# A change to a kernel

A Trainium2 kernel in Tile for eight cores. Each change is traced through the code before it is run; then its result is given, and at the end why.

## The inputs

From the reference program:

~~~python
D_MODEL = 1024
BATCH = 1
SEQ = 512
DEPTH = 2
CHUNK = 64
N_META = 16
BLOCK_Q = 128
N_PAD = BLOCK_Q - N_META
N_MIXERS = 2
D_FF = 2816
RMS_EPS = 1e-6
NEG_INF = -1e30
DA_HEADS = 8
DA_HEAD_DIM = D_MODEL // DA_HEADS // 2
DA_V_DIM = 2 * DA_HEAD_DIM
DA_QK_WIDTH = DA_HEADS * 2 * DA_HEAD_DIM
DA_IN_WIDTH = 2 * DA_QK_WIDTH + DA_HEADS * DA_V_DIM
GLA_HEADS = 4
GLA_KEY_WIDTH = D_MODEL // 2
GLA_VAL_WIDTH = D_MODEL
GLA_DK = GLA_KEY_WIDTH // GLA_HEADS
GLA_DV = GLA_VAL_WIDTH // GLA_HEADS
GLA_GATE_RANK = 16
GLA_GATE_NORM = 16.0
GLA_IN_WIDTH = 2 * GLA_KEY_WIDTH + 2 * GLA_VAL_WIDTH + GLA_GATE_RANK
N_A = (DEPTH + 1) // 2
N_B = DEPTH // 2
kernel_name = "hybrid_diffattn_gla_macaron"
_drawn_inputs = setup_float32
def setup_float32(seed: int = 0) -> dict:
    key = jax.random.key(0)
    ks = jax.random.split(key, 24)
    nrm = lambda k, shape, fan_in: jax.random.normal(k, shape, jnp.float32) * fan_in ** -0.5
    gain = lambda k, shape: 1.0 + 0.02 * jax.random.normal(k, shape, jnp.float32)
    return {
        "x": jax.random.normal(ks[0], (BATCH, SEQ, D_MODEL), jnp.float32),
        "meta": jax.random.normal(ks[1], (N_META, D_MODEL), jnp.float32),
        "ffn1_norm": gain(ks[2], (DEPTH, D_MODEL)),
        "ffn1_w_in": nrm(ks[3], (DEPTH, D_MODEL, 2 * D_FF), D_MODEL),
        "ffn1_w_out": nrm(ks[4], (DEPTH, D_FF, D_MODEL), D_FF),
        "mix_norm": gain(ks[5], (DEPTH, D_MODEL)),
        "ffn2_norm": gain(ks[6], (DEPTH, D_MODEL)),
        "ffn2_w_in": nrm(ks[7], (DEPTH, D_MODEL, 2 * D_FF), D_MODEL),
        "ffn2_w_out": nrm(ks[8], (DEPTH, D_FF, D_MODEL), D_FF),
        "da_w_in": nrm(ks[9], (N_A, D_MODEL, DA_IN_WIDTH), D_MODEL),
        "da_lambda": 0.1 * jax.random.normal(ks[10], (N_A, 4, DA_HEAD_DIM), jnp.float32),
        "da_subln": gain(ks[11], (N_A, DA_V_DIM)),
        "da_w_out": nrm(ks[12], (N_A, DA_HEADS * DA_V_DIM, D_MODEL), DA_HEADS * DA_V_DIM),
        "gla_w_in": nrm(ks[13], (N_B, D_MODEL, GLA_IN_WIDTH), D_MODEL),
        "gla_w_gate2": nrm(ks[14], (N_B, GLA_GATE_RANK, GLA_KEY_WIDTH), GLA_GATE_RANK),
        "gla_b_gate2": 0.1 * jax.random.normal(ks[15], (N_B, GLA_KEY_WIDTH), jnp.float32),
        "gla_norm": gain(ks[16], (N_B, GLA_DV)),
        "gla_w_out": nrm(ks[17], (N_B, GLA_VAL_WIDTH, D_MODEL), GLA_VAL_WIDTH),
        "final_norm": gain(ks[18], (D_MODEL,)),
    }
def setup_float32(seed=0):
    import zlib
    import numpy as np
    out = dict(_drawn_inputs(seed))
    spreads = {}
    factors = {'ffn1_norm': 3.421,
     'ffn2_norm': 5.683,
     'da_subln': 3.152,
     'gla_b_gate2': 2.676,
     'gla_norm': 6.579,
     'final_norm': 2.907}
    for name, (base, spread) in spreads.items():
        noise = np.random.default_rng([zlib.crc32(name.encode()), seed]).standard_normal(out[name].shape)
        drawn = base * np.exp(spread * noise) if base else spread * noise
        out[name] = __import__('jax').numpy.asarray(drawn.astype(out[name].dtype))
    for name, factor in factors.items():
        out[name] = (out[name] * factor).astype(out[name].dtype)
    return out
def setup_inputs():
    return {k: jnp.asarray(v).astype(jnp.bfloat16) for k, v in setup_float32(0).items()}
~~~

## The kernel

This version passes the check below. Parts that the changes do not touch are left out, as marked.

~~~python
from concourse import mybir
import concourse.bass as bass
from concourse.masks import make_identity
BF = mybir.dt.bfloat16
F32 = mybir.dt.float32
ACT = mybir.ActivationFunctionType
ALU = mybir.AluOpType
AX = mybir.AxisListType
ENG = mybir.EngineType
GROUPS = [list(range(8))]
# ... lines 11 to 17 stand in the diff
        "ffn1_w_out": (None, CORES, None),
        "ffn2_w_out": (None, CORES, None),
        "da_w_out": (None, CORES, None),
        "gla_w_out": (None, CORES, None),
# ... lines 22 to 24 left out
class Kernel:
    def __init__(self, tc, ins, outs):
        self.tc, self.nc, self.ins, self.out = tc, tc.nc, ins, outs[0]
    def bank(self, cols=512, dt=F32):
        return self.ps.tile([128, cols], dt, name="bk", tag="bk")
    def constants(self):
# ... lines 31 to 36 stand in the diff
        nc.gpsimd.memset(self.suf[:], 1.0 / 16.0)
        nc.gpsimd.affine_select(
            out=self.suf[:], in_=self.suf[:], compare_op=ALU.is_gt, fill=0.0, base=0,
# ... lines 40 to 47 stand in the diff
        nc.vector.memset(self.ind[64:128, 1:2], 1.0 / 16.0)
        self.mq = c.tile([128, 128], BF, name="mq")
        nc.vector.memset(self.mq[:], 0.0)
        self.mk = c.tile([128, 64], BF, name="mk")
# ... lines 52 to 55 left out
    def gains(self):
        nc, c, ins = self.nc, self.cp, self.ins
        pid = self.pid
        rows = c.tile([64, 128], BF, name="grows")
        nc.vector.memset(rows[:], 0.0)
        view = lambda a: a.rearrange("(k p) -> k p", p=128)
        self.gi = {}
        at = 0
        for l in range(2):
            for nm in ("ffn1_norm", "mix_norm", "ffn2_norm"):
                nc.scalar.dma_start(out=rows[at : at + 8, :], in_=view(ins[nm][l, :]))
                self.gi[nm, l] = at
                at += 8
        nc.scalar.dma_start(out=rows[at : at + 8, :], in_=view(ins["final_norm"][:]))
        self.gi["final", 0] = at
        at += 8
        nc.scalar.dma_start(out=rows[at : at + 1, :], in_=ins["da_subln"][0:1, :])
        gview = ins["gla_norm"][0:1, :]
        nc.sync.dma_start(out=rows[at + 1 : at + 2, :], in_=gview[:, bass.ds((pid % 2) * 128, 128)])
        gp = self.bank(128, BF)
        nc.tensor.transpose(gp[:, 0:64], rows[:], self.ident[0:64, 0:64])
        self.g = c.tile([128, 64], F32, name="gains")
        nc.vector.tensor_scalar(out=self.g[:, 0:56], in0=gp[:, 0:56], scalar1=32.0, scalar2=None, op0=ALU.mult)
        nc.vector.tensor_scalar(
            out=self.g[:, 56:57], in0=gp[:, 56:57], scalar1=(1.0 - LAM_INIT) * 128.0**0.5, scalar2=None, op0=ALU.mult
        )
        nc.vector.tensor_scalar(out=self.g[:, 57:58], in0=gp[:, 57:58], scalar1=16.0, scalar2=None, op0=ALU.mult)
        self.g_sub, self.g_gla = self.g[:, 56:57], self.g[:, 57:58]
# ... lines 84 to 90 stand in the diff
        nc.vector.tensor_reduce(out=s[:], in_=pr[:], axis=AX.X, op=ALU.add)
        e = c.tile([128, 2], F32, name="lexp")
        nc.scalar.activation(e[:], s[:], ACT.Exp)
        self.lamt = c.tile([128, 1], F32, name="lamt")
        nc.vector.tensor_tensor(out=self.lamt[:], in0=e[:, 0:1], in1=e[:, 1:2], op=ALU.subtract)
        nc.vector.tensor_scalar(out=self.lamt[:], in0=self.lamt[:], scalar1=LAM_INIT, scalar2=None, op0=ALU.add)
    def load_weights(self):
        nc, w, ins, pid = self.nc, self.wp, self.ins, self.pid
        self.wi, self.wo = {}, {}
        def ffn(nm, l):
            wi = w.tile([128, 8, 2, HC], BF, name=f"{nm}wi{l}")
            src = ins[nm + "_w_in"][l].rearrange("(k p) (t h) -> p k t h", p=128, t=2)
            for kk in (0, 4):
                for t in range(2):
                    nc.sync.dma_start(out=wi[:, kk : kk + 4, t, :], in_=src[:, kk : kk + 4, t, bass.ds(pid * HC, HC)])
            wo = w.tile([128, 3, D], BF, name=f"{nm}wo{l}")
            so = ins[nm + "_w_out"][l]
            nc.sync.dma_start(out=wo[:, 0:2, :], in_=so[0:256, :].rearrange("(k p) d -> p k d", p=128))
# ... lines 109 to 114 stand in the diff
            nc.sync.dma_start(out=wq[:, :, t, :], in_=src[:, :, t, bass.ds(pid * 128, 128)])
        dwo = w.tile([128, D], BF, name="dawo")
        nc.sync.dma_start(out=dwo[:], in_=ins["da_w_out"][0])
        self.daw, self.dawo = wq, dwo
        ffn("ffn2", 0)
        ffn("ffn1", 1)
        gw = w.tile([128, 8, 640 + 16], BF, name="glaw")
        src = ins["gla_w_in"][0].rearrange("(k p) h -> p k h", p=128)
        head, own, oth = pid // 2, pid, pid + 1 - (pid % 2) * 2
        for at, n, frm in (
            (0, 128, 2048 + own * 128),
            (128, 128, head * 128),
            (256, 128, 512 + head * 128),
            (384, 128, 1024 + own * 128),
            (512, 128, 1024 + oth * 128),
        ):
            nc.sync.dma_start(out=gw[:, :, at : at + n], in_=src[:, :, bass.ds(frm, n)])
        nc.sync.dma_start(out=gw[:, :, 640:656], in_=src[:, :, 3072:3088])
        gwo = w.tile([128, D], BF, name="glawo")
        nc.sync.dma_start(out=gwo[:], in_=ins["gla_w_out"][0])
        wg = w.tile([17, 128], BF, name="wg2")
        nc.sync.dma_start(out=wg[0:16, :], in_=ins["gla_w_gate2"][0])
        nc.sync.dma_start(out=wg[16:17, :], in_=ins["gla_b_gate2"][0:1, :])
# ... lines 138 to 180 stand in the diff
        self.hn[p] = every
# ... lines 182 to 188 stand in the diff
        return d
# ... lines 190 to 206 stand in the diff
        w = nx // 8
# ... lines 208 to 272 stand in the diff
            nc.vector.tensor_scalar(
                out=mdst.rearrange("p (r f) -> p r f", r=8), in0=src[:, :, 0:m], scalar1=s, scalar2=None, op0=ALU.mult
            )
    def tokens(self, p):
        x0, nx, m = PIECES[p]
        res = [(0, 16)] if m else []
        return res + [(1 + x0 // 128 + j, 128) for j in range(nx // 128)]
    def da_setup(self):
        nc, c = self.nc, self.cp
        self.qx = c.tile([128, 512], BF, name="qx")
        self.kx = c.tile([128, 512], BF, name="kx")
        self.qm = c.tile([128, 128], BF, name="qm")
        nc.gpsimd.memset(self.qm[:], 0.0)
        self.km = c.tile([128, 16], BF, name="km")
        self.v = c.tile([128, 5, 128], BF, name="vv")
        self.vx = c.tile([128, 512], BF, name="vx")
        self.vm = c.tile([128, 128], BF, name="vm")
        nc.gpsimd.memset(self.vm[:], 0.0)
        self.ab = []
        for b in range(5):
            t = c.tile([128, b * 128 + 128], BF, name=f"ab{b}")
            nc.gpsimd.memset(t[:, b * 128 :], 0.0)
            self.ab.append(t)
    def da(self, p, y):
        nc = self.nc
        x0, nx, m = PIECES[p]
        N, n = 8 * self.w[p], self.w[p]
# ... lines 300 to 310 stand in the diff
            nk = 128 * b
            tot = nk + 16
            segs = [(0, tot)] if tot <= 512 else [(0, 512), (512, 16)]
            lrs = self.sp.tile([128, 2], F32, name="lrs", tag="lrs")
            ps_ = []
            for mp in range(2):
                h = slice(64 * mp, 64 * mp + 64)
                qq = self.qm[h, :] if b == 0 else self.qx[h, (b - 1) * 128 : b * 128]
                banks = [self.bank() for _ in segs]
                if b:
                    nc.tensor.matmul(banks[0][:, 0:nk], lhsT=qq, rhs=self.kx[h, 0:nk], start=True, stop=False, skip_group_check=True)
                    nc.tensor.matmul(
                        banks[0][:, nk - 64 : nk], lhsT=self.mq[h, :], rhs=self.mk[h, :], start=False, stop=True, skip_group_check=True
# ... lines 324 to 326 left out
                nm = self.sp.tile([128, 2], F32, name="nmx", tag="nmx")
                for i, (o, wd) in enumerate(segs):
                    nc.vector.tensor_reduce(out=nm[:, i : i + 1], in_=banks[i][:, 0:wd], axis=AX.X, op=ALU.max, negate=True)
                if len(segs) == 2:
                    nc.vector.tensor_tensor(out=nm[:, 0:1], in0=nm[:, 0:1], in1=nm[:, 1:2], op=ALU.min)
                pt = self.sp.tile([128, 528], BF, name="pt", tag=f"pt{mp}")
                ls = self.sp.tile([128, 2], F32, name="ls", tag="ls")
                for i, (o, wd) in enumerate(segs):
                    nc.scalar.activation(
                        pt[:, o : o + wd], banks[i][:, 0:wd], ACT.Exp, bias=nm[:, 0:1], accum_out=ls[:, i : i + 1]
                    )
                if len(segs) == 2:
                    nc.vector.tensor_tensor(out=ls[:, 0:1], in0=ls[:, 0:1], in1=ls[:, 1:2], op=ALU.add)
                nc.vector.reciprocal(lrs[:, mp : mp + 1], ls[:, 0:1])
                ps_.append(pt)
            nc.vector.tensor_tensor(out=lrs[:, 1:2], in0=lrs[:, 1:2], in1=self.lamt[:], op=ALU.mult)
            nc.vector.tensor_scalar(out=ps_[1][:, 0:tot], in0=ps_[1][:, 0:tot], scalar1=lrs[:, 1:2], scalar2=None, op0=ALU.mult)
            nc.vector.scalar_tensor_tensor(
# ... lines 345 to 356 stand in the diff
            nc.tensor.transpose(vb[:, i * 128 : (i + 1) * 128], src, self.ident[:])
        nb = len(blocks)
        nc.scalar.copy(self.v[:, blocks[0] : blocks[0] + nb, :], vb[:, 0 : nb * 128].rearrange("p (b v) -> p b v", b=nb))
        o = self.bank()
        off = {}
        at = 0
        for b in blocks:
            if b:
                off[b] = at
# ... lines 366 to 372 stand in the diff
            aT = self.sp.tile([128, 640], BF, name="aT", tag="aT")
            nc.vector.tensor_copy(aT[:, 0 : (b + 1) * 128], tp[:, 0 : (b + 1) * 128])
            qn = 128 if b else 16
            for j in range(b + 1):
                vt = j + 1 if j < b else 0
                nc.tensor.matmul(
# ... lines 379 to 401 stand in the diff
        if m:
            mv = lambda t: t[:, nx:N].rearrange("p (r f) -> p r f", r=8)
            nc.vector.scalar_tensor_tensor(out=onv[:, :, 0:m], in0=mv(o), scalar=gain, in1=mv(rs), op0=ALU.mult, op1=ALU.mult)
        return on
    def gla_setup(self):
        nc, c = self.nc, self.cp
        self.S = c.tile([128, 256], F32, name="S")
        self.glr = c.tile([17, 528], BF, name="glr")
        nc.gpsimd.memset(self.glr[:], 1.0)
        self.gq = c.tile([128, 528], BF, name="gq")
        self.kvx = c.tile([128, 3, 512], BF, name="kvx")
        self.kvm = c.tile([128, 3, 128], BF, name="kvm")
        nc.gpsimd.memset(self.kvm[:], 0.0)
    def gla(self, p, y):
        nc = self.nc
        x0, nx, m = PIECES[p]
# ... lines 418 to 469 stand in the diff
            dc = self.sp.tile([128, 2], F32, name="dc", tag="dc")
            nc.scalar.activation(dc[:, 0 : len(chunks)], gs[:, 128 : 128 + len(chunks)], ACT.Exp)
            kd = self.sp.tile([128, 128], BF, name="kd", tag="kd")
# ... lines 473 to 560 stand in the diff
~~~

## The check

Each version is built for the chip and then run in the instruction-level simulator with its race detector on. The run must end, and the outputs must be finite and agree with the reference within bounds. A version can fail by a data race, a semaphore race, a deadlock, NaN or inf, wrong values, a read of memory that it has not written, or a refusal by the build. The simulator fills memory that was never written with NaN and refuses most reads of bytes that still belong to an earlier tile. Tile gives a tile its slot at its first write; tiles of one tag take their slots in the order in which the code first writes them, while other ready work may be reordered; a deadlock over slots is found when the kernel is built. The race detector takes semaphore waits and drains, with what follows from them, as order. Queue order serves between TensorE's matmuls and transposes, except in the row-tile case below; on another engine it does not order a compute instruction's write after an earlier compute instruction's read, whatever the distance. It also counts as data races, when nothing orders them, two engines on one PSUM bank and 32-partition quadrant, reads included; two matmuls from different row tiles of one tiling mode into one bank and quadrant; and two Pool instructions in which different Q7 cores both read or both write the same 16 partitions, the cores being counted from each operand's start partition. A wait on an engine's compute instruction covers its earlier compute instructions. Most reads of SBUF or PSUM bytes last written under another tensor's name are refused, padding included.

## Change 1, to the kernel above

~~~diff
--- before.py
+++ after.py
@@ -11,7 +11,7 @@
 CORES = ("core_a", "core_b", "hbm")
 EPS = 1e-6
 D, NT, FF, HC = 1024, 8, 2816, 352
-PIECES = [(0, 256, 2), (256, 256, 0)]
+PIECES = [(0, 128, 2), (128, 128, 0), (256, 128, 0), (384, 128, 0)]
 LAM_INIT = 0.2
 def input_shard_spec():
     return {
@@ -31,6 +31,8 @@
         nc, c = self.nc, self.cp
         self.ident = c.tile([128, 128], BF, name="ident")
         make_identity(nc, self.ident[:])
+        self.ident32 = c.tile([128, 128], F32, name="ident32")
+        make_identity(nc, self.ident32[:])
         self.ones = c.tile([128, 128], BF, name="ones")
         nc.vector.memset(self.ones[:], 1.0)
         self.suf = c.tile([128, 128], BF, name="suf")
@@ -40,8 +42,12 @@
             pattern=[[-1, 128]], channel_multiplier=1,
         )
         nc.gpsimd.memset(self.suf[64:128, 0:64], 0.0)
-        self.mhalf = c.tile([128, 1], F32, name="mhalf")
+        self.mhalf = c.tile([128, 3], F32, name="mhalf")
         nc.vector.memset(self.mhalf[:], -0.5)
+        for nm, v in (("epsD", D * EPS), ("epsA", 128 * EPS), ("epsG", 256 * EPS)):
+            t = c.tile([128, 1], F32, name=nm)
+            nc.vector.memset(t[:], v)
+            setattr(self, nm, t)
         self.ind = c.tile([128, 2], BF, name="ind")
         nc.vector.memset(self.ind[:], 0.0)
         nc.vector.memset(self.ind[0:64, 0:1], 1.0 / 16.0)
@@ -84,7 +90,7 @@
     def lam(self):
         nc, c = self.nc, self.cp
         lp = c.tile([128, 4, 64], BF, name="lp")
-        nc.scalar.dma_start(out=lp[:], in_=self.ins["da_lambda"][0:1].rearrange("a b c -> a (b c)").partition_broadcast(128) if False else self.ins["da_lambda"][0].partition_broadcast(128))
+        nc.scalar.dma_start(out=lp[:], in_=self.ins["da_lambda"][0].partition_broadcast(128))
         pr = c.tile([128, 2, 64], F32, name="lpr")
         nc.vector.tensor_tensor(out=pr[:], in0=lp[:, 0::2, :], in1=lp[:, 1::2, :], op=ALU.mult)
         s = c.tile([128, 2], F32, name="lsum")
@@ -109,6 +115,7 @@
             nc.sync.dma_start(out=wo[0:96, 2, :], in_=so[256:352, :])
             self.wi[nm, l], self.wo[nm, l] = wi, wo
         ffn("ffn1", 0)
+        self.load_own()
         wq = w.tile([128, 8, 3, 128], BF, name="daw")
         src = ins["da_w_in"][0].rearrange("(k p) (t h) -> p k t h", p=128, t=3)
         for t in range(3):
@@ -138,43 +145,80 @@
         self.gw, self.gwo, self.wg = gw, gwo, wg
         ffn("ffn2", 1)
     def load_x(self):
-        nc, c = self.nc, self.cp
+        nc = self.nc
+        self.xt = []
+        for p, (x0, nx, m) in enumerate(PIECES):
+            t = self.io.tile([128, D], BF, name=f"xt{p}", tag=f"xt{p}", offset=2048 * p)
+            nc.scalar.dma_start(out=t[:], in_=self.ins["x"][0, x0 : x0 + nx, :])
+            self.xt.append(t)
+            if p == 0:
+                self.xm = self.io.tile([16, D], BF, name="xm", tag="xm", offset=8192)
+                nc.scalar.dma_start(out=self.xm[:], in_=self.ins["meta"][:, :])
+    def load_own(self):
+        nc = self.nc
         self.xin = []
         for i, (x0, nx, m) in enumerate(PIECES):
             w = nx // 8
-            t = self.io.tile([m + w, D], BF, name=f"xin{i}", tag=f"xin{i}", offset=2048 * i)
+            t = self.io.tile([m + w, D], BF, name=f"xin{i}", tag=f"xin{i}", offset=10240 + 2048 * i)
             if m:
                 nc.sync.dma_start(out=t[0:m, :], in_=self.ins["meta"][bass.ds(self.pid * m, m), :])
             nc.sync.dma_start(out=t[m : m + w, :], in_=self.ins["x"][0, bass.ds(self.pid * w + x0, w), :])
             self.xin.append(t)
-    def transpose_x(self, p):
+    def start(self, p):
+        nc = self.nc
+        x0, nx, m = PIECES[p]
+        n = self.w[p]
+        gi = self.gi["ffn1_norm", 0]
+        hn = self.hp.tile([128, 8, 8, n], BF, name="hn", tag=f"hn{p}")
+        parts = [(self.xt[p], 128, m, 16)] + ([(self.xm, 16, 0, m)] if m else [])
+        todo = []
+        for i, (xt, rows, at, cnt) in enumerate(parts):
+            xs = self.io.tile([128, D], BF, name="xs", tag=f"xs{i}{p % 2}", offset=18432 + 2048 * (2 if i else p % 2))
+            v = self.sp.tile([128, 2], F32, name="xv", tag=f"xv{i}")
+            nc.scalar.activation(xs[0:rows, :], xt[0:rows, :], ACT.Square, accum_out=v[0:rows, 0:1])
+            nc.vector.tensor_scalar(out=v[0:rows, 0:1], in0=v[0:rows, 0:1], scalar1=D * EPS, scalar2=None, op0=ALU.add)
+            nc.gpsimd.tensor_tensor(out=v[0:rows, 1:2], in0=v[0:rows, 0:1], in1=self.mhalf[0:rows, 0:1], op=ALU.pow)
+            nc.vector.tensor_scalar(out=xs[0:rows, :], in0=xt[0:rows, :], scalar1=v[0:rows, 1:2], scalar2=None, op0=ALU.mult)
+            todo.append((xs, rows, at, cnt))
+        yield
+        for xs, rows, at, cnt in todo:
+            pt = self.bank(1024, BF)
+            for k in range(8):
+                nc.tensor.transpose(pt[:, k * rows : (k + 1) * rows], xs[0:rows, k * 128 : (k + 1) * 128], self.ident[0:rows, 0:rows])
+            ptv = pt[:, 0 : 8 * rows].rearrange("p (k r f) -> p r k f", k=8, r=8)
+            gb = self.g[:, gi : gi + 4].unsqueeze(1).unsqueeze(3).broadcast_to([128, 8, 4, cnt])
+            nc.vector.tensor_tensor(out=hn[:, :, 0:4, at : at + cnt], in0=ptv[:, :, 0:4, :], in1=gb, op=ALU.mult)
+            for k in range(4, 8):
+                nc.scalar.activation(hn[:, :, k, at : at + cnt], ptv[:, :, k, :], ACT.Copy, scale=self.g[:, gi + k : gi + k + 1])
+        self.hn[p] = hn
+    def own(self, p):
         nc = self.nc
         n = self.w[p]
         pt = self.bank(8 * n, BF)
         for k in range(8):
             nc.tensor.transpose(pt[:, k * n : (k + 1) * n], self.xin[p][:, k * 128 : (k + 1) * 128], self.ident[0:n, 0:n])
         nc.vector.tensor_copy(self.h[p][:], pt[:, 0 : 8 * n].rearrange("p (k n) -> p k n", k=8))
-    def norm_stats(self, p):
-        nc, n = self.nc, self.w[p]
-        sq = self.sp.tile([128, 8, n], BF, name="sq", tag="sq")
-        nc.scalar.activation(sq[:], self.h[p][:], ACT.Square)
-        return sq
-    def norm_apply(self, p, sq, gi, out):
-        nc, n = self.nc, self.w[p]
-        hg = self.sp.tile([128, 8, n], F32, name="hg", tag="hg")
-        g = self.g[:, gi : gi + 8].unsqueeze(2).broadcast_to([128, 8, n])
-        nc.vector.tensor_tensor(out=hg[:], in0=self.h[p][:], in1=g, op=ALU.mult)
-        pm = self.pn.tile([128, 512], F32, name="nm", tag="nm")
-        for k in range(8):
-            nc.tensor.matmul(pm[:, 0:n], lhsT=self.ones[:], rhs=sq[:, k, :], start=k == 0, stop=k == 7)
-        rs = self.sp.tile([128, n], F32, name="rs", tag=f"rs{p}")
-        nc.vector.tensor_scalar(out=rs[:], in0=pm[:, 0:n], scalar1=D * EPS, scalar2=None, op0=ALU.add)
-        nc.gpsimd.tensor_tensor(out=rs[:], in0=rs[:], in1=self.mhalf[:].broadcast_to(list(rs.shape)), op=ALU.pow)
-        nc.vector.tensor_tensor(out=out, in0=hg[:], in1=rs[:].unsqueeze(1).broadcast_to([128, 8, n]), op=ALU.mult)
+    def rsqrt(self, x, out, t, eps_tile, eps):
+        nc = self.nc
+        if self.lnexp:
+            nc.scalar.activation(t, x, ACT.Ln, bias=eps_tile)
+            nc.scalar.activation(out, t, ACT.Exp, scale=-0.5)
+            return
+        i32 = mybir.dt.int32
+        v = self.sp.tile([128, t.shape[-1]], F32, name="nv", tag="nv")
+        u = self.sp.tile([128, t.shape[-1]], F32, name="nu", tag="nu")
+        nc.vector.tensor_scalar(out=v[:], in0=x, scalar1=eps, scalar2=None, op0=ALU.add)
+        nc.vector.tensor_scalar(
+            out=t.bitcast(i32), in0=v[:].bitcast(i32), scalar1=-0.5, scalar2=float(0x5F3759DF), op0=ALU.mult, op1=ALU.add
+        )
+        for i in range(2):
+            nc.vector.scalar_tensor_tensor(out=u[:], in0=t, scalar=-0.5, in1=t, op0=ALU.mult, op1=ALU.mult)
+            nc.vector.tensor_tensor(out=u[:], in0=u[:], in1=v[:], op=ALU.mult)
+            nc.vector.scalar_tensor_tensor(out=out if i else t, in0=u[:], scalar=1.5, in1=t, op0=ALU.add, op1=ALU.mult)
     def gather(self, p, hs):
-        nc, tc, n = self.nc, self.tc, self.w[p]
+        tc, n = self.tc, self.w[p]
         every = self.hp.tile([128, 8, 8, n], BF, name="hn", tag=f"hn{p}")
-        with tc.collective(replica_groups=GROUPS, shared_outs=[every[:]], sems=1) as cc:
+        with tc.collective(replica_groups=GROUPS, shared_outs=[every[:]], sems=1, stream="ag") as cc:
             (s,) = cc.sems
             inc = cc.remote_dma_broadcast_einops(every[:], hs[:], remote_sem=s, repeat="R p k f -> S p R k f")
             cc.wait_inc(s, inc, acquire=[every[:]])
@@ -182,7 +226,7 @@
     def reduce(self, p, y):
         tc, n = self.tc, self.w[p]
         d = self.hp.tile([128, 8, n], BF, name="d", tag=f"d{p}")
-        with tc.collective(replica_groups=GROUPS, shared_outs=[d[:]], shared_ins=[y[:]], sems=1) as cc:
+        with tc.collective(replica_groups=GROUPS, shared_outs=[d[:]], shared_ins=[y[:]], sems=1, stream="rs") as cc:
             (s,) = cc.sems
             inc = cc.remote_dma_broadcast_einops(d[:], y[:], remote_sem=s, reduce="R p S k f -> S p k f", op=ALU.add)
             cc.wait_inc(s, inc, acquire=[d[:]], acquire_for_writing=[y[:]])
@@ -190,17 +234,27 @@
     def post(self, p, y, coef, gi, last):
         nc, n = self.nc, self.w[p]
         d = self.reduce(p, y)
-        yield
+        yield 4.3
         h = self.h[p]
         nc.vector.scalar_tensor_tensor(out=h[:], in0=d[:], scalar=coef, in1=h[:], op0=ALU.mult, op1=ALU.add)
-        sq = self.norm_stats(p)
-        yield
+        sq = self.sp.tile([128, 8, n], BF, name="sq", tag="sq")
+        nc.scalar.activation(sq[:], h[:], ACT.Square)
+        hg = self.sp.tile([128, 8, n], F32, name="hg", tag="hg")
+        g = self.g[:, gi : gi + 8].unsqueeze(2).broadcast_to([128, 8, n])
+        nc.vector.tensor_tensor(out=hg[:], in0=h[:], in1=g, op=ALU.mult)
+        yield 0.9
+        pm = self.pn.tile([128, 512], F32, name="nm", tag="nm")
+        for k in range(8):
+            nc.tensor.matmul(pm[:, 0:n], lhsT=self.ones[:], rhs=sq[:, k, :], start=k == 0, stop=k == 7)
+        rs = self.sp.tile([128, n], F32, name="rs", tag="rs")
+        t = self.sp.tile([128, n], F32, name="rt", tag="rt")
+        self.rsqrt(pm[:, 0:n], rs[:], t[:], self.epsD[:], D * EPS)
         hs = self.sp.tile([128, 8, n], BF, name="hs", tag=f"hs{p}")
-        self.norm_apply(p, sq, gi, hs[:])
-        if not last:
+        nc.vector.tensor_tensor(out=hs[:], in0=hg[:], in1=rs[:].unsqueeze(1).broadcast_to([128, 8, n]), op=ALU.mult)
+        if last:
+            self.emit_out(p, hs)
+        else:
             self.gather(p, hs)
-        else:
-            self.emit_out(p, hs)
     def emit_out(self, p, hs):
         nc, tc = self.nc, self.tc
         x0, nx, m = PIECES[p]
@@ -208,65 +262,85 @@
         pt = self.bank(1024, BF)
         for k in range(8):
             nc.tensor.transpose(pt[0:w, k * 128 : (k + 1) * 128], hs[:, k, m : m + w], self.ident[:])
-        o = self.sp.tile([w, D], BF, name="o", tag=f"o{p}")
+        o = self.sp.tile([w, D], BF, name="o", tag="o")
         nc.vector.tensor_copy(o[:, 0:512], pt[0:w, 0:512])
         nc.scalar.copy(o[:, 512:1024], pt[0:w, 512:1024])
-        every = self.io.tile([w, 8, D], BF, name="oe", tag="oe", offset=0)
-        with tc.collective(replica_groups=GROUPS, shared_outs=[every[:]], sems=1) as cc:
+        every = self.io.tile([w, 8, D], BF, name="oe", tag=f"oe{p % 2}", offset=16384 * (p % 2))
+        with tc.collective(replica_groups=GROUPS, shared_outs=[every[:]], sems=1, stream="ag") as cc:
             (s,) = cc.sems
             inc = cc.remote_dma_broadcast_einops(every[:], o[:], remote_sem=s, repeat="R p f -> S p R f")
             cc.wait_inc(s, inc, acquire=[every[:]])
         nc.sync.dma_start(out=self.out[0, x0 : x0 + nx, :].rearrange("(r p) d -> p r d", r=8), in_=every[:])
-    def proj(self, p, w, M=128):
+    def tick(self, us):
+        self.now += us
+        while self.queue and self.queue[0][0] <= self.now:
+            self.step(self.queue.pop(0))
+    def step(self, item):
+        due, seq, p, g = item
+        d = next(g, None)
+        if d is not None:
+            self.queue.append((max(due, self.now) + d, seq, p, g))
+            self.queue.sort(key=lambda i: i[:2])
+    def drain(self, p=None):
+        while any(p is None or i[2] == p for i in self.queue):
+            item = self.queue.pop(0)
+            self.now = max(self.now, item[0])
+            self.step(item)
+    def push(self, p, g):
+        self.seq += 1
+        self.step((self.now, self.seq, p, g))
+    def proj(self, p, w, M=128, bank=None, at=0):
         nc, N = self.nc, 8 * self.w[p]
-        b = self.bank()
+        b = self.bank() if bank is None else bank
         for k in range(8):
-            nc.tensor.matmul(b[0:M, 0:N], lhsT=w(k), rhs=self.hn[p][:, :, k, :], start=k == 0, stop=k == 7)
+            nc.tensor.matmul(b[0:M, at : at + N], lhsT=w(k), rhs=self.hn[p][:, :, k, :], start=k == 0, stop=k == 7, skip_group_check=True)
         return b
     def out_proj(self, p, y, parts):
         nc, N, n = self.nc, 8 * self.w[p], self.w[p]
-        for m0 in (0, 4):
-            banks = []
-            for m in range(m0, m0 + 4):
-                b = self.bank()
-                banks.append(b)
+        per = 512 // N
+        groups = [list(range(m, min(m + per, 8))) for m in range(0, 8, per)]
+        banks = [self.bank() for _ in groups]
+        for ms, b in zip(groups, banks):
+            for j, m in enumerate(ms):
                 for i, (w, r) in enumerate(parts[:-1]):
-                    nc.tensor.matmul(b[:, 0:N], lhsT=w(m), rhs=r, start=i == 0, stop=False)
-            for m in range(m0, m0 + 4):
-                b = banks[m - m0]
+                    nc.tensor.matmul(b[:, j * N : j * N + N], lhsT=w(m), rhs=r, start=i == 0 and j == 0, stop=False, skip_group_check=True)
+        for q, (ms, b) in enumerate(zip(groups, banks)):
+            for j, m in enumerate(ms):
                 w, r = parts[-1]
-                nc.tensor.matmul(b[:, 0:N], lhsT=w(m), rhs=r, start=len(parts) == 1, stop=True)
-                src = b[:, 0:N].rearrange("p (s f) -> p s f", s=8)
-                if m % 2:
-                    nc.scalar.copy(y[:, :, m, :], src)
-                else:
-                    nc.vector.tensor_copy(y[:, :, m, :], src)
-                yield
+                nc.tensor.matmul(
+                    b[:, j * N : j * N + N], lhsT=w(m), rhs=r, start=len(parts) == 1 and j == 0, stop=True, skip_group_check=True
+                )
+            src = b[:, 0 : len(ms) * N].rearrange("p (j s f) -> p s j f", j=len(ms), s=8)
+            dst = y[:, :, ms[0] : ms[0] + len(ms), :]
+            if q % 2:
+                nc.scalar.copy(dst, src)
+            else:
+                nc.vector.tensor_copy(dst, src)
     def ffn(self, nm, l, p, y):
         nc, N = self.nc, 8 * self.w[p]
         wi, wo = self.wi[nm, l], self.wo[nm, l]
         acts = []
         for i, M in enumerate((128, 128, 96)):
-            g = self.proj(p, lambda k: wi[:, k, 0, i * 128 : i * 128 + M], M)
-            yield
-            u = self.proj(p, lambda k: wi[:, k, 1, i * 128 : i * 128 + M], M)
-            sg = self.sp.tile([128, N], BF, name="sg", tag=f"sg{p}")
-            nc.scalar.activation(sg[0:M, :], g[0:M, 0:N], ACT.Silu)
-            a = self.sp.tile([128, N], BF, name="a", tag=f"act{i}{p}")
-            nc.vector.tensor_tensor(out=a[0:M, :], in0=sg[0:M, :], in1=u[0:M, 0:N], op=ALU.mult)
+            b = self.proj(p, lambda k: wi[:, k, 0, i * 128 : i * 128 + M], M)
+            sg = self.sp.tile([128, N], BF, name="sg", tag="sg")
+            nc.scalar.activation(sg[0:M, :], b[0:M, 0:N], ACT.Silu)
+            self.proj(p, lambda k: wi[:, k, 1, i * 128 : i * 128 + M], M, b, N)
+            a = self.sp.tile([128, N], BF, name="a", tag=f"act{i}")
+            nc.vector.tensor_tensor(out=a[0:M, :], in0=sg[0:M, :], in1=b[0:M, N : 2 * N], op=ALU.mult)
             acts.append(a)
-            yield
+            self.tick(N * 16 * 0.515e-3)
         parts = [
             ((lambda m, i=i, M=M: wo[0:M, i, m * 128 : (m + 1) * 128]), acts[i][0:M, :])
             for i, M in enumerate((128, 128, 96))
         ]
-        yield from self.out_proj(p, y, parts)
+        self.out_proj(p, y, parts)
+        self.now += N * 24 * 0.515e-3
     def split(self, p, b, xdst, mdst, scale=None):
         nc = self.nc
         x0, nx, m = PIECES[p]
         n = self.w[p]
         P = xdst.shape[0]
-        src = b[0:P, 0 : 8 * n].rearrange("p (r f) -> p r f", r=8)
+        src = b[0:P, :].rearrange("p (r f) -> p r f", r=8)
         s = 1.0 if scale is None else scale
         nc.scalar.activation(xdst.rearrange("p (r f) -> p r f", r=8), src[:, :, m:n], ACT.Copy, scale=s)
         if m:
@@ -300,11 +374,12 @@
         W = self.daw
         xs = slice(x0, x0 + nx)
         q = self.proj(p, lambda k: W[:, k, 0, :])
-        yield
-        self.split(p, q, self.qx[:, xs], self.qm[:, 0:16], 0.125)
+        self.split(p, q[:, 0:N], self.qx[:, xs], self.qm[:, 0:16], 0.125)
         kk = self.proj(p, lambda k: W[:, k, 1, :])
-        yield
-        self.split(p, kk, self.kx[:, xs], self.km[:])
+        self.split(p, kk[:, 0:N], self.kx[:, xs], self.km[:])
+        vp = self.proj(p, lambda k: W[:, k, 2, :])
+        self.split(p, vp[:, 0:N], self.vx[:, xs], self.vm[:, 0:16])
+        yield 1.8
         toks = self.tokens(p)
         state = {}
         def scores(b):
@@ -345,12 +420,9 @@
                 out=self.ab[b][:, 0:tot], in0=ps_[0][:, 0:tot], scalar=lrs[:, 0:1], in1=ps_[1][:, 0:tot], op0=ALU.mult, op1=ALU.subtract
             )
         blocks = [t for t, _ in toks]
-        for b in blocks:
+        for b in reversed(blocks):
             scores(b)
-            yield
-        vp = self.proj(p, lambda k: W[:, k, 2, :])
-        self.split(p, vp, self.vx[:, xs], self.vm[:, 0:16])
-        yield
+        yield 0.5
         vb = self.bank(1024, BF)
         for i, t in enumerate(blocks):
             src = self.vm[:] if t == 0 else self.vx[:, (t - 1) * 128 : t * 128]
@@ -366,7 +438,7 @@
                 at += 128
         if m:
             off[0] = at
-        for b in blocks:
+        for b in reversed(blocks):
             tp = self.bank(1024, BF)
             for j in range(b + 1):
                 nc.tensor.transpose(tp[:, j * 128 : (j + 1) * 128], self.ab[b][:, j * 128 : (j + 1) * 128], self.ident[:])
@@ -379,23 +451,24 @@
                     o[:, off[b] : off[b] + qn], lhsT=self.v[:, vt, :], rhs=aT[:, j * 128 : j * 128 + qn],
                     start=j == 0, stop=j == b, skip_group_check=True,
                 )
-            yield
-        sq = self.sp.tile([128, N], BF, name="osq", tag=f"osq{p}")
+        sq = self.sp.tile([128, N], BF, name="osq", tag="osq0")
         nc.scalar.activation(sq[:], o[:, 0:N], ACT.Square)
-        on = self.headnorm(p, [sq], o, self.g_sub, 128 * EPS)
-        yield
-        yield from self.out_proj(p, y, [(lambda mm: self.dawo[:, mm * 128 : (mm + 1) * 128], on[:])])
-    def headnorm(self, p, sqs, o, gain, eps):
+        yield 0.5
+        on = self.headnorm(p, [sq], o, self.g_sub, self.epsA[:])
+        yield 0.1
+        self.out_proj(p, y, [(lambda mm: self.dawo[:, mm * 128 : (mm + 1) * 128], on[:])])
+        yield 0.6
+    def headnorm(self, p, sqs, o, gain, eps_tile):
         nc = self.nc
         x0, nx, m = PIECES[p]
         N, n = 8 * self.w[p], self.w[p]
         sm = self.bank()
-        for i, s in enumerate(sqs):
-            nc.tensor.matmul(sm[:, 0:N], lhsT=self.ones[:], rhs=s[:], start=i == 0, stop=i == len(sqs) - 1)
+        for q, sq in enumerate(sqs):
+            nc.tensor.matmul(sm[:, 0:N], lhsT=self.ones[:], rhs=sq[:], start=q == 0, stop=q == len(sqs) - 1)
+        t = self.sp.tile([128, N], F32, name="ort", tag="ort")
         rs = self.sp.tile([128, N], F32, name="ors", tag="ors")
-        nc.vector.tensor_scalar(out=rs[:], in0=sm[:, 0:N], scalar1=eps, scalar2=None, op0=ALU.add)
-        nc.gpsimd.tensor_tensor(out=rs[:], in0=rs[:], in1=self.mhalf[:].broadcast_to(list(rs.shape)), op=ALU.pow)
-        on = self.sp.tile([128, N], BF, name="on", tag=f"on{p}")
+        self.rsqrt(sm[:, 0:N], rs[:], t[:], eps_tile, None)
+        on = self.sp.tile([128, N], BF, name="on", tag="on")
         onv = on[:].rearrange("p (r f) -> p r f", r=8)
         xv = lambda t: t[:, 0:nx].rearrange("p (r f) -> p r f", r=8)
         nc.vector.scalar_tensor_tensor(out=onv[:, :, m:n], in0=xv(o), scalar=gain, in1=xv(rs), op0=ALU.mult, op1=ALU.mult)
@@ -418,52 +491,47 @@
         N, n = 8 * self.w[p], self.w[p]
         W = self.gw
         xs = slice(16 + x0, 16 + x0 + nx)
-        og = self.proj(p, lambda k: W[:, k, 0:128])
-        sil = self.sp.tile([128, N], BF, name="sil", tag=f"sil{p}")
-        nc.scalar.activation(sil[:], og[:, 0:N], ACT.Silu)
-        yield
-        gl = self.proj(p, lambda k: W[:, k, 640:656], 16)
-        self.split(p, gl, self.glr[0:16, xs], self.glr[0:16, 0:16])
-        yield
-        q = self.proj(p, lambda k: W[:, k, 128:256])
-        self.split(p, q, self.gq[:, xs], self.gq[:, 0:16], 128.0**-0.5)
-        yield
         toks = self.tokens(p)
-        st = []
-        for t, rows in toks:
+        nt = len(toks)
+        zb = self.proj(p, lambda k: W[:, k, 640:656], 16)
+        self.split(p, zb[0:16, 0:N], self.glr[0:16, xs], self.glr[0:16, 0:16])
+        kv = self.bank()
+        for i in range(3):
+            self.proj(p, lambda k: W[:, k, 256 + 128 * i : 384 + 128 * i], bank=kv, at=i * N)
+        z = self.bank()
+        ls = self.sp.tile([128, 2, 128], BF, name="lsg", tag="lsg")
+        az = self.sp.tile([128, 2, 128], F32, name="az", tag="az")
+        for i, (t, rows) in enumerate(toks):
             c0 = 16 + (t - 1) * 128 if t else 0
-            zb = self.bank()
-            nc.tensor.matmul(zb[0:rows, 0:128], lhsT=self.glr[:, c0 : c0 + rows], rhs=self.wg[:], start=True, stop=True)
-            az = self.sp.tile([128, 128], F32, name="az", tag="az")
-            nc.scalar.activation(az[0:rows, :], zb[0:rows, 0:128], ACT.Abs)
-            nc.scalar.activation(az[0:rows, :], az[0:rows, :], ACT.Exp, scale=-1.0)
-            nc.scalar.activation(az[0:rows, :], az[0:rows, :], ACT.Ln, bias=1.0)
-            ls = self.sp.tile([128, 128], BF, name="lsg", tag=f"lsg{t % 3}")
-            nc.vector.scalar_tensor_tensor(
-                out=ls[0:rows, :], in0=zb[0:rows, 0:128], scalar=0.0, in1=az[0:rows, :], op0=ALU.min, op1=ALU.subtract
-            )
-            st.append(ls)
-        yield
+            zs, a_ = z[0:rows, i * 128 : i * 128 + 128], az[0:rows, i, :]
+            nc.tensor.matmul(zs, lhsT=self.glr[:, c0 : c0 + rows], rhs=self.wg[:], start=True, stop=True, skip_group_check=True)
+            nc.scalar.activation(a_, zs, ACT.Abs)
+            nc.scalar.activation(a_, a_, ACT.Exp, scale=-1.0)
+            nc.scalar.activation(a_, a_, ACT.Ln, bias=1.0)
+            nc.vector.scalar_tensor_tensor(out=ls[0:rows, i, :], in0=zs, scalar=0.0, in1=a_, op0=ALU.min, op1=ALU.subtract)
+        kvv = kv[:, 0 : 3 * N].rearrange("p (i r f) -> p i r f", i=3, r=8)
         for i in range(3):
-            b = self.proj(p, lambda k: W[:, k, 256 + 128 * i : 384 + 128 * i])
-            self.split(p, b, self.kvx[:, i, x0 : x0 + nx], self.kvm[:, i, 0:16])
-            yield
-        kvs = []
-        for t, rows in toks:
+            nc.vector.tensor_copy(self.kvx[:, i, x0 : x0 + nx].rearrange("p (r f) -> p r f", r=8), kvv[:, i, :, m:n])
+            if m:
+                nc.vector.tensor_copy(self.kvm[:, i, 0:16].rearrange("p (r f) -> p r f", r=8), kvv[:, i, :, 0:m])
+        yield 2.2
+        oq = self.proj(p, lambda k: W[:, k, 128:256])
+        self.split(p, oq[:, 0:N], self.gq[:, xs], self.gq[:, 0:16], 128.0**-0.5)
+        self.proj(p, lambda k: W[:, k, 0:128], bank=oq, at=N)
+        og = self.sp.tile([128, N], F32, name="og", tag="og")
+        nc.vector.tensor_scalar(out=og[:], in0=oq[:, N : 2 * N], scalar1=-60.0, scalar2=None, op0=ALU.max)
+        yield 1.2
+        vts, kds, dcs = [], [], []
+        for i, (t, rows) in enumerate(toks):
             kb = self.bank(1024, BF)
-            for i in range(3):
-                src = self.kvx[:, i, (t - 1) * 128 : t * 128] if t else self.kvm[:, i, :]
-                nc.tensor.transpose(kb[:, i * 128 : (i + 1) * 128], src, self.ident[:])
-            kvs.append(kb)
-        yield
-        oo, ot = self.bank(), self.bank()
-        for i, (t, rows) in enumerate(toks):
-            ls, kb = st[i], kvs[i]
+            for j in range(3):
+                src = self.kvx[:, j, (t - 1) * 128 : t * 128] if t else self.kvm[:, j, :]
+                nc.tensor.transpose(kb[:, j * 128 : (j + 1) * 128], src, self.ident[:])
             chunks = [(0, 64), (64, 64)] if t else [(0, 16)]
             gs = self.bank()
-            nc.tensor.matmul(gs[0:rows, 0:128], lhsT=self.suf[0:rows, 0:rows], rhs=ls[0:rows, :], start=True, stop=True, skip_group_check=True)
+            nc.tensor.matmul(gs[0:rows, 0:128], lhsT=self.suf[0:rows, 0:rows], rhs=ls[0:rows, i, :], start=True, stop=True, skip_group_check=True)
             nc.tensor.matmul(
-                gs[:, 128 : 128 + len(chunks)], lhsT=ls[0:rows, :], rhs=self.ind[0:rows, 0 : len(chunks)], start=True, stop=True, skip_group_check=True
+                gs[:, 128 : 128 + len(chunks)], lhsT=ls[0:rows, i, :], rhs=self.ind[0:rows, 0 : len(chunks)], start=True, stop=True, skip_group_check=True
             )
             eg = self.sp.tile([128, 128], F32, name="eg", tag="eg")
             nc.scalar.activation(eg[0:rows, :], gs[0:rows, 0:128], ACT.Exp)
@@ -473,88 +541,128 @@
             nc.vector.tensor_tensor(out=kd[0:rows, :], in0=kb[0:rows, 0:128], in1=eg[0:rows, :], op=ALU.mult)
             vv = self.sp.tile([128, 256], BF, name="gv", tag="gv")
             nc.scalar.copy(vv[0:rows, :], kb[0:rows, 128:384])
+            vts.append(vv)
+            kds.append(kd)
+            dcs.append(dc)
+        sl = self.sp.tile([128, N], F32, name="sl", tag="sl")
+        nc.scalar.activation(sl[:], og[:], ACT.Exp, scale=-1.0)
+        nc.scalar.activation(sl[:], sl[:], ACT.Ln, bias=1.0)
+        nc.scalar.activation(sl[:], sl[:], ACT.Exp, scale=-1.0)
+        sil = self.sp.tile([128, N], F32, name="sil", tag="sil")
+        yield 0.5
+        oo = self.bank()
+        todo = []
+        for i, (t, rows) in enumerate(toks):
+            chunks = [(0, 64), (64, 64)] if t else [(0, 16)]
+            kvp = self.bank()
             for ci, (r0, rn) in enumerate(chunks):
-                kvp = self.bank()
-                nc.tensor.matmul(kvp[:, 0:256], lhsT=kd[r0 : r0 + rn, :], rhs=vv[r0 : r0 + rn, :], start=True, stop=True)
+                nc.tensor.matmul(
+                    kvp[:, ci * 256 : ci * 256 + 256], lhsT=kds[i][r0 : r0 + rn, :], rhs=vts[i][r0 : r0 + rn, :], start=True, stop=True,
+                    skip_group_check=True,
+                )
+            for ci, (r0, rn) in enumerate(chunks):
+                src = kvp[:, ci * 256 : ci * 256 + 256]
                 if t == 0:
-                    nc.vector.tensor_copy(self.S[:], kvp[:, 0:256])
+                    nc.vector.tensor_copy(self.S[:], src)
                 else:
                     nc.vector.scalar_tensor_tensor(
-                        out=self.S[:], in0=self.S[:], scalar=dc[:, ci : ci + 1], in1=kvp[:, 0:256], op0=ALU.mult, op1=ALU.add
+                        out=self.S[:], in0=self.S[:], scalar=dcs[i][:, ci : ci + 1], in1=src, op0=ALU.mult, op1=ALU.add
                     )
-                Sb = self.sp.tile([128, 256], BF, name="Sb", tag="Sb")
+                Sb = self.sp.tile([128, 256], BF, name="Sb", tag=f"Sb{len(todo)}")
                 nc.scalar.copy(Sb[:], self.S[:])
-                if t:
-                    qa = 16 + (t - 1) * 128 + r0
-                    oa = (t - 1) * 128 + r0 - x0
-                else:
-                    qa, oa = 0, nx
-                for hb, bk in enumerate((oo, ot)):
-                    nc.tensor.matmul(
-                        bk[:, oa : oa + rn], lhsT=Sb[:, hb * 128 : hb * 128 + 128], rhs=self.gq[:, qa : qa + rn], start=True, stop=True,
-                        skip_group_check=True,
-                    )
-                yield
+                todo.append((Sb, 16 + (t - 1) * 128 + r0, r0, rn) if t else (Sb, 0, nx, rn))
+        nc.vector.tensor_tensor(out=sil[:], in0=og[:], in1=sl[:], op=ALU.mult)
+        yield 0.5
+        for Sb, qa, oa, rn in todo:
+            for hb in range(2):
+                nc.tensor.matmul(
+                    oo[:, hb * N + oa : hb * N + oa + rn], lhsT=Sb[:, hb * 128 : hb * 128 + 128], rhs=self.gq[:, qa : qa + rn], start=True, stop=True,
+                    skip_group_check=True,
+                )
         sqs = []
-        for i, b in enumerate((oo, ot)):
+        for i in range(2):
             s = self.sp.tile([128, N], BF, name="osq", tag=f"osq{i}")
-            nc.scalar.activation(s[:], b[:, 0:N], ACT.Square)
+            nc.scalar.activation(s[:], oo[:, i * N : i * N + N], ACT.Square)
             sqs.append(s)
-        on = self.headnorm(p, sqs, oo, self.g_gla, 256 * EPS)
+        yield 0.3
+        on = self.headnorm(p, sqs, oo, self.g_gla, self.epsG[:])
         nc.vector.tensor_tensor(out=on[:], in0=on[:], in1=sil[:], op=ALU.mult)
-        yield
-        yield from self.out_proj(p, y, [(lambda mm: self.gwo[:, mm * 128 : (mm + 1) * 128], on[:])])
+        yield 0.1
+        self.out_proj(p, y, [(lambda mm: self.gwo[:, mm * 128 : (mm + 1) * 128], on[:])])
+        yield 0.6
     def run(self):
         tc, nc = self.tc, self.nc
         self.w = [m + nx // 8 for _, nx, m in PIECES]
         np_ = len(PIECES)
+        self.now, self.seq, self.queue, self.lnexp = 0.0, 0, [], False
         with (
             tc.sbuf_pool(name="const", bufs=1) as self.cp,
             tc.sbuf_pool(name="weights", bufs=1) as self.wp,
             tc.sbuf_pool(name="io", bufs=1) as self.io,
             tc.sbuf_pool(name="work", bufs=2) as self.sp,
-            tc.sbuf_pool(name="xch", bufs=2) as self.hp,
+            tc.sbuf_pool(name="xch", bufs=1) as self.hp,
             tc.psum_pool(name="ps", bufs=7) as self.ps,
             tc.psum_pool(name="pn", bufs=1) as self.pn,
         ):
+            self.load_x()
             self.pid = nc.sync.partition_id()
             self.h = [self.cp.tile([128, 8, n], F32, name=f"h{i}") for i, n in enumerate(self.w)]
             self.hn = [None] * np_
-            self.load_x()
+            nc.scalar.preload_act_table(ACT.Silu)
             self.constants()
             self.gains()
             self.load_weights()
-            self.lam()
             self.da_setup()
             self.gla_setup()
-            with tc.manual_schedule(engines={ENG.PE, ENG.Activation, ENG.DVE}):
-                for p in range(np_):
-                    self.transpose_x(p)
-                    sq = self.norm_stats(p)
-                    hs = self.sp.tile([128, 8, self.w[p]], BF, name="hs", tag=f"hs{p}")
-                    self.norm_apply(p, sq, self.gi["ffn1_norm", 0], hs[:])
-                    self.gather(p, hs)
+            with tc.manual_schedule(engines={ENG.PE, ENG.Activation, ENG.DVE, ENG.Pool}):
+                starts = [self.start(p) for p in range(np_)]
+                next(starts[0])
+                next(starts[0], None)
+                next(starts[1])
                 stages = [
-                    (lambda p, y: self.ffn("ffn1", 0, p, y), 0.5, self.gi["mix_norm", 0]),
-                    (self.da, 1.0, self.gi["ffn2_norm", 0]),
-                    (lambda p, y: self.ffn("ffn2", 0, p, y), 0.5, self.gi["ffn1_norm", 1]),
-                    (lambda p, y: self.ffn("ffn1", 1, p, y), 0.5, self.gi["mix_norm", 1]),
-                    (self.gla, 1.0, self.gi["ffn2_norm", 1]),
-                    (lambda p, y: self.ffn("ffn2", 1, p, y), 0.5, self.gi["final", 0]),
+                    (("ffn1", 0), 0.5, self.gi["mix_norm", 0]),
+                    ("da", 1.0, self.gi["ffn2_norm", 0]),
+                    (("ffn2", 0), 0.5, self.gi["ffn1_norm", 1]),
+                    (("ffn1", 1), 0.5, self.gi["mix_norm", 1]),
+                    ("gla", 1.0, self.gi["ffn2_norm", 1]),
+                    (("ffn2", 1), 0.5, self.gi["final", 0]),
                 ]
-                pend = None
                 for si, (fn, coef, gi) in enumerate(stages):
-                    for p in range(np_):
-                        y = self.hp.tile([128, 8, 8, self.w[p]], BF, name="y", tag=f"y{p}")
-                        for i, _ in enumerate(fn(p, y)):
-                            if pend is not None and i in (3, 4):
-                                next(pend, None)
-                        if pend is not None:
-                            for _ in pend:
-                                pass
-                        pend = self.post(p, y, coef, gi, si == len(stages) - 1)
-                        next(pend)
-                for _ in pend:
-                    pass
+                    last = si == len(stages) - 1
+                    if isinstance(fn, tuple):
+                        self.lnexp = False
+                        for p in range(np_):
+                            self.drain(p)
+                            y = self.hp.tile([128, 8, 8, self.w[p]], BF, name="y", tag=f"y{p}")
+                            self.ffn(fn[0], fn[1], p, y)
+                            if si == 0:
+                                if p + 1 < np_:
+                                    next(starts[p + 1], None)
+                                if p + 2 < np_:
+                                    next(starts[p + 2])
+                                self.own(p)
+                            self.push(p, self.post(p, y, coef, gi, last))
+                            self.tick(0)
+                    else:
+                        self.lnexp = True
+                        nc.scalar.preload_act_table_set("natural_log_exp_and_others")
+                        if fn == "da":
+                            self.lam()
+                        ys = [self.hp.tile([128, 8, 8, self.w[p]], BF, name="y", tag=f"y{p}") for p in range(np_)]
+                        gens = [getattr(self, fn)(p, ys[p]) for p in range(np_)]
+                        if fn == "da":
+                            order = "00 10 01 11 02 03 20 04 21 12 13 14 30 31 22 23 24 32 33 34"
+                        else:
+                            order = "00 01 02 10 03 11 04 05 12 06 13 20 14 15 21 16 22 23 30 24 25 31 26 32 33 34 35 36"
+                        lastph = 4 if fn == "da" else 6
+                        for o in order.split():
+                            p, ph = int(o[0]), int(o[1])
+                            if ph == 0:
+                                self.drain(p)
+                            us = next(gens[p])
+                            if ph == lastph:
+                                self.push(p, self.post(p, ys[p], coef, gi, last))
+                            self.tick(us)
+                self.drain()
 def kernel(tc, ins, outs):
     Kernel(tc, ins, outs).run()
~~~

### Trace

1. Inventory, in diff order.
   - `PIECES`: four pieces of 128 tokens; w = 18, 16, 16, 16, so N = 144 or 128.
   - Constants: `ident32`, a wider `mhalf`, `epsD/epsA/epsG`; a simpler `lam` load.
   - `load_x`, `load_own`, `start`, `own`: io tiles at byte offsets 0 to 24576; each core builds the first `hn` itself.
   - `rsqrt`: Ln/Exp form, or an integer seed with two Newton steps.
   - Collectives gain streams `ag` and `rs`; `post` is cut into timed phases; `oe` gets two offsets.
   - `tick/step/drain/push`: a build-time queue.
   - `proj`, `out_proj`, `ffn`: several column groups share one PSUM bank.
   - `da`: V projection moved earlier, blocks reversed. `headnorm` takes an eps tile.
   - `gla`: phases; `kv`, `z`, `oq`, `kvp`, `oo` each hold several results in one bank.
   - `run`: `xch` bufs 1, Pool scheduled by hand, phase-order strings.

2. io offsets. `xt` takes 0..8192, `xm` 8192..10240, `xin` 10240..18432, `xs` 18432..24576. `oe` is 8*1024*2 = 16384 bytes at 0 and at 16384. Do inputs overlap one another? No, the ranges abut. `oe` overlaps only tiles whose last reads lie in the first stage, and Tile tracks those.

3. `start`. Piece 0: `ptv` splits 8*128 columns as (k, r, f = 16), and `xs` of the meta rows as f = 2. Writes go to `hn[..., 2:18]` and `hn[..., 0:2]`, filling n = 18. Pieces 1 to 3 have m = 0 and fill 0:16. Is the DVE operand `gb` too deep? It has three free dimensions (r, k, f), as does `ptv`, within the step/count pairs. `v[:, 1:2]` is written by Pool before the DVE reads it. The generator calls: piece 0 both halves, piece 1 first half; then at p = 0 piece 1 second half and piece 2 first half, and so on until p = 2 finishes piece 3. Every `hn[p]` exists before `ffn(p)`.

4. `rsqrt`. With `lnexp` False, `v` is x+eps, the seed is -0.5*bits + 0x5F3759DF in fp32 arithmetic, rounding to about 64 integer units, or about 1e-5 relative. Two Newton steps follow, `u = -0.5*t*t*v`, `out = (u+1.5)*t`. Values hold. `headnorm` passes `eps=None`; could it reach the False branch? `da` and `gla` generators run only where `self.lnexp = True`, and they end before the next stage.

5. `out_proj`, N = 144: per = 3, groups of 3, 3 and 2, 432 columns at most. The first matmul (`i == 0 and j == 0`) clears the bank's bits; group j = 1 finds them clear and overwrites, then accumulates. The Trainium skill's PSUM page names this idiom (first_mm only on the first matmul in the bank, disjoint columns). The last part follows with `start` only when it is the sole part and j = 0. Sums are right.

6. `ffn` puts gate at 0:N and up at N:2N, at most 288 columns. The up chain's `start` clears bits only, not the gate data. Does ACT read the bank while PE writes it? Tile orders different engines on one bank.

7. `da` order `00 10 01 11 02 03 20 04 21 12 13 ...`. `21` needs `kx` from 00, 10 and 20: all earlier. `12` needs `v` blocks from `02`: earlier. Bank `o` lives from phase 2 to phase 3, always adjacent (`02 03`, `12 13`, `22 23`, `32 33`), so seven slots do not lock. Score block b = 4 takes two banks per map, and each map's half `h` has its own banks, so row halves 0:64 and 64:128 do not share one in the printed lines. Lines 324 to 326 are left out.

8. `gla` slots at bufs 2. `kd`, `gv`, `dc`: two for piece 0 at `02`, read at `03`; piece 1 writes at `12`, after. `og`: third write at `21`, after `03`. `sil`: third at `23`, after `05`. `oo` is first written in phase 4 and read in 5, adjacent each time. No cycle appears.

9. `gla` phase 3. `kvp = self.bank()` now stands outside the chunk loop. For t = 1 the chunks are (0, 64) and (64, 64). Trip 0: `lhsT=kds[i][0:64, :]`, `rhs=vts[i][0:64, :]`, out `kvp[:, 0:256]`. Trip 1: `lhsT=kds[i][64:128, :]`, `rhs=vts[i][64:128, :]`, out `kvp[:, 256:512]`. K is 64 in both and each output covers 128 partitions, so the tiling mode is the same; the operands start at partitions 0 and 64, hence two row tiles. Each output covers 128 partitions, all four quadrants. `kvp` is 512 fp32, one 2 KiB bank.

10. Does anything order trip 1 after trip 0? Between them stands no other instruction: the two matmuls are issued back to back, and the DVE reads of `kvp` come in the second `for ci` loop, after both. The shared inputs `kds[i]` and `vts[i]` were ready before trip 0. The Trainium skill's PSUM page says that different row tiles may not access one bank at the same time and that software must separate them; disjoint columns do not help. Tile gives two TensorE instructions on one bank queue order only, which the check does not accept across row tiles. Before the change, `kvp = self.bank()` stood inside the chunk loop, so each row tile had its own bank; that separation is gone.

11. Is it met on all pieces? t = 0 has one chunk (0, 16) and is clean. t = 1, 2, 3 and 4, one per piece, each issue the pair. Piece 0 meets it at `03`.

12. Remaining places. The `oo` matmuls contract 128 rows, one row tile. `z` uses 17 rows from partition 0; `gs` starts at partition 0. `kv` and `oq` contract 128 rows. `transpose` of meta rows starts at partition 0. None splits rows.

13. Weighing. Slots, offsets, accumulate flags and arithmetic close in steps 2 to 8. The `kvp` pair is fixed by issue order and happens on every schedule: two row tiles write one bank and its quadrants with nothing between. The forecast is a data race reported at the first `gla` piece, on the PSUM bank of `kvp`.

Verdict before the run: it fails with a data race (chance of passing: 4 in 100).

### Result

The version failed with a data race.

~~~text
concourse.bass_interp.WorkerRaceCondition: Worker process crashed during simulation: 1 (exit code 1), 2 (exit code 1), 3 (exit code 1), 4 (exit code 1), 5 (exit code 1), 6 (exit code 1), 7 (exit code 1)
Worker 1 raised bass_rust.PsumBankConflict: PSUM bank conflict (core 0): PE WRITE(bk_2662) and the earlier PE WRITE(bk_2662) both use PSUM bank 0, partitions 0-31, and nothing orders them: the earlier instruction is PE instruction #2690 and engine PE is only synchronized with PE instructions through #2636. PSUM collision: two Tensor Engine matmuls from different row tiles (stationary operands at SBUF partitions 0 and 64, tiling mode 64x128) write the same PSUM bank quadrant (partitions 0-127 and 0-127) without ordering. The PE array runs different row tiles of one tiling mode concurrently; on  [cut]
Prior Instruction I-2663 :  PE Matmult out=[dt.float32@bk_2662_set:[[512, 128], [1, 256]]] in=[dt.bfloat16@gv_2598_set:[[256, 64], [1, 256]], dt.bfloat16@kd_2596_set:[[128, 64], [1, 128]]] start_tensor_calc=True stop_tensor_calc=True tile_size=(64, 128) tile_position=(0, 0) ldweights=False  layer=timed_kernel
Current Instruction I-2664 :  PE Matmult out=[dt.float32@bk_2662_set+256:[[512, 128], [1, 256]]] in=[dt.bfloat16@gv_2598_set+16384:[[256, 64], [1, 256]], dt.bfloat16@kd_2596_set+8192:[[128, 64], [1, 128]]] start_tensor_calc=True stop_tensor_calc=True tile_size=(64, 128) tile_position=(64, 0) ldweights=False  update:S[PE_88]+=2 layer=timed_kernel
Prior Instruction Traceback:
File "kernel.py", line 668, in kernel
Kernel(tc, ins, outs).run()
File "kernel.py", line 662, in run
us = next(gens[p])
File "kernel.py", line 559, in gla
nc.tensor.matmul(
~~~

## Trying a fix

Steps 9 and 10 already found this fault. `bk_2662` is `kvp`: I-2663 writes columns 0:256 with `kd` rows from partition 0, and I-2664 writes at +256 with rows from partition 64, in mode 64x128. Each chunk needs its own bank; the printed message is cut.

~~~diff
--- before.py
+++ after.py
@@ -555,12 +555,12 @@
         for i, (t, rows) in enumerate(toks):
             chunks = [(0, 64), (64, 64)] if t else [(0, 16)]
-            kvp = self.bank()
+            kvps = [self.bank() for _ in chunks]
             for ci, (r0, rn) in enumerate(chunks):
                 nc.tensor.matmul(
-                    kvp[:, ci * 256 : ci * 256 + 256], lhsT=kds[i][r0 : r0 + rn, :], rhs=vts[i][r0 : r0 + rn, :], start=True, stop=True,
+                    kvps[ci][:, 0:256], lhsT=kds[i][r0 : r0 + rn, :], rhs=vts[i][r0 : r0 + rn, :], start=True, stop=True,
                     skip_group_check=True,
                 )
             for ci, (r0, rn) in enumerate(chunks):
-                src = kvp[:, ci * 256 : ci * 256 + 256]
+                src = kvps[ci][:, 0:256]
                 if t == 0:
                     nc.vector.tensor_copy(self.S[:], src)
~~~

The two row tiles now write different banks, since both tiles are live until DVE has read them. Phase 3 holds at most three `kvps` banks for piece 0, and only `oo` outlives a phase, between 4 and 5, so seven slots suffice. Values and `S` order stay the same. The main risk is a fault that the first stop hid, in later `gla` phases, the last `ffn` or `emit_out` with its two `oe` offsets; passing remains likely. Chance of passing: 83 in 100.

The patched version passed the check.

The run confirms that separate banks clear the race and that the forecast's hidden fault did not appear; the patched version was not run on a chip. It cures the fault, and gives up one part of the change, the packing of both chunks' results into one bank. "Each chunk needs its own bank" is too strong: an ordering between the two matmuls would also serve.

## Why change 1 failed

The rule that decides the case is in the Trainium skill's PSUM page: matmuls of different row tiles of one tiling mode must not write one bank and quadrant unordered. Before the change a fresh bank was taken inside the chunk loop, which kept these lines safe. A chip would be harmed too: the same page reports this collision as measured, with error 1004 at four or more fp32 columns per matmul, far fewer than here.

The trace in hindsight. The forecast was right, and steps 9 and 10 decided it. Step 2 is false in "`oe` overlaps only tiles whose last reads lie in the first stage": `oe` is tagged `oe{p % 2}` with `offset=16384 * (p % 2)`, so pieces 0 and 2 share bytes, as do 1 and 3, and the earlier `oe` is read by the output DMA in the last stage. Step 7's remark on score halves covers only the printed lines; lines 324 to 326 are left out, as it said. Step 5 worked only N = 144; for N = 128, `per` is 4. The patched version settles the doubts over slots, offsets, accumulate flags and the integer seed under this check.

To carry over. When a change packs several matmul results into one PSUM bank, compare the start partitions of the stationary operands: contraction slices at 0:64 and 64:128 are different row tiles, and where they are of one tiling mode and their outputs share a 32-partition quadrant they need separate banks or an ordering between them beyond queue order.
